# A change to a kernel

A Trainium2 kernel in Tile. Each change is traced through the code before it is run; then its result is given, and at the end why.

## The inputs

From the reference program:

~~~python
D_MODEL = 1024
BATCH = 1
SEQ = 4096
DEPTH = 1
D_MIX = D_MODEL
NORM_EPS = 1e-6
GLA_HEADS = 4
GLA_DK = 64
GLA_DV = 128
GLA_KW = GLA_HEADS * GLA_DK
GLA_VW = GLA_HEADS * GLA_DV
GLA_GATE_RANK = 16
GLA_TAU = 16.0
GLA_CHUNK = 64
RWKV_HEAD = 64
RWKV_W = D_MIX - GLA_VW
RWKV_HEADS = RWKV_W // RWKV_HEAD
RWKV_DECAY_RANK = 64
RWKV_A_RANK = 64
RWKV_GN_EPS = 64e-5
GLA_SPLITS = (GLA_KW, GLA_KW, GLA_VW, GLA_GATE_RANK, GLA_VW)
RWKV_SHIFT_SPLITS = (RWKV_W, RWKV_W, RWKV_W, RWKV_DECAY_RANK, RWKV_A_RANK)
GLA_IN = sum(GLA_SPLITS)
RWKV_SHIFT_W = sum(RWKV_SHIFT_SPLITS)
RWKV_IN = RWKV_SHIFT_W + RWKV_W
IN_WIDTH = GLA_IN + RWKV_IN
kernel_name = "hymba_gla_rwkv7_hybrid"
_drawn_inputs = setup_inputs
def setup_inputs(seed: int = 0) -> dict:
    key = jax.random.key(seed)
    ks = jax.random.split(key, 20)
    n = jax.random.normal
    L = DEPTH
    return {
        "x": n(ks[0], (BATCH, SEQ, D_MODEL), jnp.float32),
        "norm_w": 1.0 + 0.05 * n(ks[1], (L, D_MODEL), jnp.float32),
        "w_in": n(ks[2], (L, D_MODEL, IN_WIDTH), jnp.float32) * D_MODEL ** -0.5,
        "gla_gate_up": n(ks[3], (L, GLA_GATE_RANK, GLA_KW), jnp.float32) * GLA_GATE_RANK ** -0.5,
        "gla_gate_bias": 0.1 * n(ks[4], (L, GLA_KW), jnp.float32),
        "gla_norm_w": 1.0 + 0.05 * n(ks[5], (L, GLA_DV), jnp.float32),
        "rwkv_mu": jax.random.uniform(ks[6], (L, RWKV_SHIFT_W), jnp.float32),
        "rwkv_w0": jax.random.uniform(ks[7], (L, RWKV_W), jnp.float32, -6.0, -1.0),
        "rwkv_w_up": 0.1 * n(ks[8], (L, RWKV_DECAY_RANK, RWKV_W), jnp.float32),
        "rwkv_a0": 0.1 * n(ks[9], (L, RWKV_W), jnp.float32),
        "rwkv_a_up": 0.1 * n(ks[10], (L, RWKV_A_RANK, RWKV_W), jnp.float32),
        "rwkv_k_k": 0.85 + 0.05 * n(ks[11], (L, RWKV_W), jnp.float32),
        "rwkv_k_a": 1.0 + 0.05 * n(ks[12], (L, RWKV_W), jnp.float32),
        "rwkv_r_k": 0.1 * n(ks[13], (L, RWKV_HEADS, RWKV_HEAD), jnp.float32),
        "rwkv_ln_w": 1.0 + 0.05 * n(ks[14], (L, RWKV_W), jnp.float32),
        "rwkv_ln_b": 0.02 * n(ks[15], (L, RWKV_W), jnp.float32),
        "w_out": n(ks[16], (L, D_MIX, D_MODEL), jnp.float32) * D_MIX ** -0.5,
        "final_norm_w": 1.0 + 0.05 * n(ks[17], (D_MODEL,), jnp.float32),
    }
def setup_inputs(seed=0):
    import zlib
    import numpy as np
    out = dict(_drawn_inputs(seed))
    spreads = {}
    factors = {'gla_gate_bias': 3.511,
     'gla_norm_w': 2.685,
     'rwkv_w_up': 4.182,
     'rwkv_a0': 4.006,
     'rwkv_k_k': 3.057,
     'rwkv_k_a': 2.926,
     'rwkv_ln_w': 3.357,
     'rwkv_ln_b': 7.878}
    for name, (base, spread) in spreads.items():
        noise = np.random.default_rng([zlib.crc32(name.encode()), seed]).standard_normal(out[name].shape)
        drawn = base * np.exp(spread * noise) if base else spread * noise
        out[name] = __import__('jax').numpy.asarray(drawn.astype(out[name].dtype))
    for name, factor in factors.items():
        out[name] = (out[name] * factor).astype(out[name].dtype)
    return out
~~~

## The kernel

This version passes the check below.

~~~python
import math
from contextlib import ExitStack
import concourse.bass as bass
import concourse.tile as tile
from concourse import bass_isa, mybir
from concourse.masks import make_identity
from concourse._compat import with_exitstack
F32 = mybir.dt.float32
F16 = mybir.dt.float16
I32 = mybir.dt.int32
U8 = mybir.dt.uint8
AF = mybir.ActivationFunctionType
ALU = mybir.AluOpType
AX = mybir.AxisListType
PSUM = bass.MemoryType.PSUM
DRAM = bass.MemoryType.DRAM
P = 128
DM = 1024
KT = 8
TB = 512
C = 64
NW = {"r": 4, "g": 3, "o": 2}
NSA = 1
NXR = 2
NEWTON = {"a": "a", "g": "a", "c": "c"}
NM = {"g": 5, "r": 5}
STEP = 4
LAG = 2.3
XL = 0.0
PB = {"inr": 1, "ing": 1, "ino": 1, "ch": 1, "y": 1, "ab": 2, "g": 1}
NC = TB // C
DECAY = math.exp(-0.5)
W_WA = 0
W_R, W_RK, W_RV, W_RG = 1, 5, 9, 13
W_Q, W_K, W_V, W_GG = 17, 19, 21, 25
NWT = 29
PK_MU = 0
PK_W0 = 13
PK_A0 = 17
PK_KK = 21
PK_KA = 25
PK_RK = 29
PK_LW = 33
PK_LB = 37
PK_GB = 41
PK_GN = 43
PK_NW = 44
PK_FN = 52
NPK = 60
CK_BONES = 0
CK_GONES = 32
CK_C64 = 64
CK_MC = 128
CK_MG = 256
CK_SM = 384
CK_GM = 896
NCK = 1408
@with_exitstack
def hymba_kernel(ctx, tc, xT, wt, wg, wo, wua, gup, pk, ck, out):
    nc = tc.nc
    nc.scalar.preload_act_table_set("exp_and_others")
    NT = out.shape[1]
    NB = NT // TB
    one = ctx.enter_context(tc.tile_pool(name="one", bufs=1))
    wp = ctx.enter_context(tc.tile_pool(name="wp", bufs=1))
    big = ctx.enter_context(tc.tile_pool(name="big", bufs=1))
    un = ctx.enter_context(tc.tile_pool(name="un", bufs=1))
    rt = ctx.enter_context(tc.tile_pool(name="rt", bufs=1))
    dr = ctx.enter_context(tc.tile_pool(name="dr", bufs=1, space=DRAM))
    psp = ctx.enter_context(tc.tile_pool(name="psp", bufs=1, space=PSUM))
    TABLES = ("pkt", "scl", "invs", "hinv", "mu_s", "omu_s", "carry", "wosc", "woinv", "gnh")
    now = [0.0]
    streams = []
    ready, used, busy = {}, {}, {}
    def parts(ap):
        if ap.tensor.name.rsplit("_", 1)[0] in TABLES:
            return []
        if ap.space == DRAM:
            return [(ap.tensor.name, 0)]
        a = ap.start_partition()
        return [(ap.tensor.name, h) for h in range(a // 64, (a + ap.shape[0] - 1) // 64 + 1)]
    def place(eng, t, d):
        q = busy.setdefault(eng, [])
        while q and q[0][1] < now[0] - 100:
            q.pop(0)
        i = 0
        for i, (a, e) in enumerate(q):
            if t + d <= a:
                break
            t = max(t, e)
        else:
            i = len(q)
        q.insert(i, (t, t + d))
        return t
    def account(eng, out, ins, d, lag):
        rdy = lambda k: (lambda r: r[0] - 0.1 if r[1] == eng and eng in "VSG" else r[0])(ready.get(k, (0.0, "")))
        t = max([0.0] + [rdy(k) for a in ins for k in parts(a)]
                + [used.get(k, 0.0) for k in parts(out)]
                + [rdy(k) for k in parts(out) if eng != "T"])
        if eng == "T":
            t = max(t, now[0])
            now[0] = t + d
        else:
            t = place(eng, t, d)
        for a in ins:
            for k in parts(a):
                used[k] = max(used.get(k, 0.0), t + d + 0.1)
        for k in parts(out):
            ready[k] = (t + d + lag, eng)
    RATE = {"V": (0.07, 1 / 960), "S": (0.2, 1 / 1400), "G": (0.07, 1.6 / 960)}
    class Engine:
        def __init__(self, name, eng):
            self.name, self.eng = name, eng
        def __getattr__(self, op):
            f = getattr(self.eng, op)
            def call(*a, **kw):
                aps = [x for x in list(a) + list(kw.values()) if isinstance(x, bass.AP)]
                if aps:
                    o, ins = aps[0], aps[1:]
                    n = max(math.prod(x.shape) // max(x.shape[0], 1) for x in aps)
                    if self.name == "T":
                        r = ins[-1] if op == "matmul" else ins[0]
                        n = math.prod(r.shape) // r.shape[0] if op == "matmul" else r.shape[0]
                        account("T", o, ins, n * (4 if r.dtype == F32 else 1) / 2400, 0.25)
                    elif self.name == "D":
                        b = math.prod(o.shape) * (2 if o.dtype == F16 else 4)
                        account("D", o, ins, max(0.06, b / 3.6e5), LAG)
                    else:
                        fix, per = RATE[self.name]
                        account(self.name, o, ins, fix + n * per, 0.2)
                return f(*a, **kw)
            return call
    def after(*what):
        t = 0.0
        for x in what:
            if isinstance(x, tuple):
                r = ring.get((x[0], F32))
                for i in range(x[1] if r else 0):
                    y = r[1][(r[0] + i) % len(r[1])]
                    t = max([t] + [used.get(k, 0.0) for k in parts(y)])
            else:
                t = max([t] + [ready.get(k, (0.0, ""))[0] for k in parts(x)])
        return t
    def spawn(gen, prio):
        streams.append([prio, 0.0, None, gen])
    def run():
        while streams:
            can = [s for s in streams if s[2] is None or s[2]()]
            go = [s for s in can if s[1] <= now[0]]
            if not go:
                now[0] = min(s[1] for s in can)
                continue
            s = min(go, key=lambda s: s[0])
            try:
                y = next(s[3])
            except StopIteration:
                streams.remove(s)
                continue
            s[1], s[2] = (now[0], y) if callable(y) else (y, None)
    V, S, G, T, D = (Engine(n, e) for n, e in (("V", nc.vector), ("S", nc.scalar), ("G", nc.gpsimd), ("T", nc.tensor), ("D", nc.sync)))
    ring = {}
    def sb(pool, shape, dt, tag, bufs=1):
        key = (tag, dt)
        if key not in ring:
            ring[key] = [0, [pool.tile(shape, dt, tag=f"{tag}_{i}", name=f"{tag}_{i}") for i in range(bufs)]]
        r = ring[key]
        t = r[1][r[0] % len(r[1])]
        r[0] += 1
        return t
    def tmp():
        return sb(rt, [P, TB], F32, "xr", NXR)
    f4 = lambda t: t.rearrange("p (c t) -> p c t", c=4)
    f3 = lambda t: t.rearrange("p (c t) -> p c t", c=NC)
    xp = [[sb(big, [P, 2, 2, TB], F16, f"x16_{i}_{k}") for k in range(KT // 2)] for i in range(2)]
    x16 = [[x[k // 2][:, k % 2] for k in range(KT)] for x in xp]
    mfree = {k: [sb(big, [P, TB], F32, f"mg{k}{i}") for i in range(n)] for k, n in NM.items()}
    xfirst = (mfree["g"] + mfree["r"])[:KT]
    wot = lambda: sb(wp, [P, 2, KT, P], F16, "wo", NW["o"])
    for k in range(KT):
        D.dma_start(xfirst[k], xT[P * k:P * k + P, 0:TB])
    pkt = sb(one, [P, NPK], F32, "pkt")
    D.dma_start(pkt, pk)
    bones = sb(one, [P, 32], F32, "bones")
    gones = sb(one, [P, 32], F32, "gones")
    c64 = sb(one, [P, 64], F32, "c64")
    smask = sb(one, [P, TB], U8, "smask")
    gmask = sb(one, [P, TB], U8, "gmask")
    D.dma_start(bones, ck[:, CK_BONES:CK_BONES + 32])
    D.dma_start(gones, ck[:, CK_GONES:CK_GONES + 32])
    D.dma_start(c64, ck[:, CK_C64:CK_C64 + 64])
    for m_, o_ in ((smask, CK_SM), (gmask, CK_GM)):
        mt = tmp()
        D.dma_start(mt, ck[:, o_:o_ + TB])
        V.tensor_copy(m_, mt)
    mtmp = tmp().rearrange("p (a i) -> p a i", a=4)[:, 0:2]
    D.dma_start(mtmp, ck[:, CK_MC:CK_MC + 256].rearrange("p (m i) -> p m i", m=2))
    mc = sb(one, [P, 4, P], U8, "mc")
    mg = sb(one, [P, 4, P], U8, "mg")
    for i in range(4):
        V.tensor_copy(mc[:, i, :], mtmp[:, 0, :])
        V.tensor_copy(mg[:, i, :], mtmp[:, 1, :])
    ident = sb(one, [P, P], F32, "ident")
    make_identity(nc, ident)
    wuat = sb(one, [P, 512], F32, "wuat")
    D.dma_start(wuat, wua)
    gupt = sb(one, [P, 256], F32, "gupt")
    G.memset(gupt, 0.0)
    for g in range(4):
        D.dma_start(gupt[32 * g:32 * g + 16, :], gup)
    half_p = sb(one, [P, 12], F32, "half_p")
    V.tensor_scalar_mul(half_p, pkt[:, PK_W0:PK_W0 + 12], 0.5)
    hka = sb(one, [P, 8], F32, "hka")
    V.tensor_scalar_mul(hka[:, 0:4], pkt[:, PK_KA:PK_KA + 4], 0.5)
    V.tensor_scalar(hka[:, 4:8], pkt[:, PK_KA:PK_KA + 4], -0.5, 1.0, ALU.mult, ALU.add)
    omu = sb(one, [P, 13], F32, "omu")
    V.tensor_scalar(omu, pkt[:, PK_MU:PK_MU + 13], -1.0, 1.0, ALU.mult, ALU.add)
    mu_s = sb(one, [P, 13], F32, "mu_s")
    omu_s = sb(one, [P, 13], F32, "omu_s")
    invs = sb(one, [P, 32], F32, "invs")
    hinv = sb(one, [P, 32], F32, "hinv")
    carry = sb(one, [P, 13], F32, "carry")
    V.memset(carry, 0.0)
    gnh = sb(one, [P, 4], F32, "gnh")
    Sst = [sb(one, [P, 64], F32, f"Sst{p}") for p in range(4)]
    Gst = [sb(one, [P, P], F32, f"Gst{j}") for j in range(2)]
    for t in Sst + Gst:
        G.memset(t, 0.0)
    NBUF = 2
    De = [sb(un, [P, NC, P], F32, f"De{i}") for i in range(NBUF)]
    Do = [sb(un, [P, NC, P], F32, f"Do{i}") for i in range(NBUF)]
    Nb = [sb(un, [P, NC, P], F32, f"Nb{i}") for i in range(NBUF)]
    TT = [sb(un, [P, NC, 64], F32, f"TT{i}") for i in range(NBUF)]
    SC = [sb(un, [P, 4, P], F32, f"SC{i}") for i in range(1)]
    for i in range(NBUF):
        G.memset(De[i], 0.0)
        V.memset(Do[i], 0.0)
        G.memset(Nb[i], 0.0)
        V.memset(TT[i], 0.0)
    G.memset(SC[0], 0.0)
    def pow2(mx, s_out, i_out):
        b = sb(rt, [P, 4], F32, "pw", 4)
        V.tensor_scalar_max(b[:, 0:1], mx, 1e-30)
        V.tensor_scalar(b[:, 1:2].bitcast(I32), b[:, 0:1].bitcast(I32), 0x7F800000, None, ALU.bitwise_and)
        V.tensor_scalar(s_out.bitcast(I32), b[:, 1:2].bitcast(I32), -1.0, float(268 << 23), ALU.mult, ALU.add)
        V.tensor_scalar(i_out.bitcast(I32), b[:, 1:2].bitcast(I32), float(-(14 << 23)), None, ALU.add)
    def absmax_scale(src, s_out, i_out):
        m = sb(rt, [P, 2], F32, "am", 4)
        V.tensor_reduce(m[:, 0:1], src, op=ALU.max, axis=AX.XY if len(src.shape) == 3 else AX.X, apply_absolute_value=True)
        G.partition_all_reduce(m[:, 1:2], m[:, 0:1], P, bass_isa.ReduceOp.absmax)
        pow2(m[:, 1:2], s_out, i_out)
    raws = [xp[1][i].rearrange("p k a t -> p (k a t)").bitcast(F32).rearrange("p (k t) -> p k t", k=KT) for i in range(4)]
    hls = [wot(), wot()]
    wdr = [dr.tile([2, P, KT, P], F16, tag=f"wdr{i}", name=f"wdr{i}") for i in range(NWT + KT)]
    wgs = sb(one, [P, 2, KT, 32], F16, "wgs")
    scl = sb(one, [P, 40], F32, "scl")
    wosc = sb(one, [P, KT], F32, "wosc")
    woinv = sb(one, [P, KT], F32, "woinv")
    nwx = sb(one, [P, 10], F32, "nwx")
    split_done = set()
    def split(src, sc, h, l):
        S.activation(h, src, AF.Copy, scale=sc)
        V.scalar_tensor_tensor(l, src, sc, h, ALU.mult, ALU.subtract)
    def get_w(i, st="g"):
        if i not in split_done:
            yield lambda: i in split_done
        if st == "o":
            if done["W"] < NWT + KT:
                yield lambda: done["W"] == NWT + KT
            w = wot()
            w = [w[:, 0], w[:, 1]]
        else:
            w = [sb(wp, [P, KT, P], F16, "w" + st, NW[st]) for _ in range(2)]
        for a in range(2):
            D.dma_start(w[a], wdr[i][a])
        return w
    def load_raw(n, i):
        D.dma_start(raws[n % 4], wt[i] if i < NWT else wo[i - NWT])
    def split_w(n, i):
        raw, hl = raws[n % 4], hls[n % 2]
        if i >= NWT:
            k = i - NWT
            absmax_scale(raw, wosc[:, k:k + 1], woinv[:, k:k + 1])
            split(raw, wosc[:, k:k + 1], hl[:, 0], hl[:, 1])
        else:
            iv = invs[:, i:i + 1]
            absmax_scale(raw, scl[:, i:i + 1], iv)
            split(raw, scl[:, i:i + 1], hl[:, 0], hl[:, 1])
            V.tensor_scalar(iv, iv, nwx[:, 9:10], 0.125 if W_Q <= i < W_K else 1.0, ALU.mult, ALU.mult)
            if W_R <= i < W_RG or i == W_WA:
                j = i - 1 if i else 12
                V.tensor_tensor(mu_s[:, j:j + 1], pkt[:, j:j + 1], iv, ALU.mult)
                V.tensor_tensor(omu_s[:, j:j + 1], omu[:, j:j + 1], iv, ALU.mult)
            elif i >= W_GG or W_RG <= i < W_Q:
                V.tensor_scalar_mul(hinv[:, i:i + 1], iv, 0.5)
                if i >= W_GG:
                    h = i - W_GG
                    V.tensor_tensor(gnh[:, h:h + 1], hinv[:, i:i + 1], pkt[:, PK_GN:PK_GN + 1], ALU.mult)
        D.dma_start(wdr[i].rearrange("a p k t -> p a (k t)"), hl.rearrange("p a k t -> p a (k t)"))
        split_done.add(i)
        done["W"] += 1
    def w_order():
        a = [W_WA] + [w + p for p in range(4) for w in (W_RK, W_R, W_RV, W_RG)]
        g = [x for j in range(2) for x in (W_K + j, W_Q + j, W_V + 2 * j, W_V + 2 * j + 1, W_GG + 2 * j, W_GG + 2 * j + 1)]
        o = []
        while a or g:
            o += a[:3] + g[:2]
            a, g = a[3:], g[2:]
        return o + [NWT + n for n in range(KT)]
    def newton(src, mul, add, mx, st):
        v = sb(rt, [P, P], F32, "nv" + NEWTON[st])
        y = sb(rt, [P, P], F32, "ny" + st)
        t = sb(rt, [P, P], F32, "nt" + NEWTON[st])
        if mx is not None:
            V.tensor_scalar_max(v, src, mx)
        else:
            V.tensor_scalar(v, src, mul, add, ALU.mult, ALU.add)
        V.tensor_scalar(t.bitcast(I32), v.bitcast(I32), 1, None, ALU.logical_shift_right)
        V.tensor_scalar(y.bitcast(I32), t.bitcast(I32), -1.0, float(0x5F1FFFF9), ALU.mult, ALU.add)
        for a, c in ((-0.703952253, 1.681913948), (-0.5, 1.5000003)):
            V.tensor_tensor(t, y, y, ALU.mult)
            V.scalar_tensor_tensor(t, t, a, v, ALU.mult, ALU.mult)
            V.scalar_tensor_tensor(y, t, c, y, ALU.add, ALU.mult)
        return y
    def stat_mm(ps, ones, src):
        for g in range(4):
            T.matmul(ps[32 * g:32 * g + 32, 0:P], lhsT=ones, rhs=src[:, P * g:P * g + P], start=True, stop=True)
    def bcast(rows, heads, o, st):
        d = sb(dr, [heads, 4, P], F32, "bcd" + st, 2)
        if heads == 2:
            D.dma_start(d.rearrange("h g t -> g h t"), rows[0:P:16])
        else:
            D.dma_start(d[0], rows[0:P:32])
        n = P // heads
        D.dma_start(o, d.rearrange("h g t -> h (g t)").unsqueeze(1).broadcast_to((heads, n, TB)))
    def pbank(tag):
        return sb(psp, [P, TB], F32, tag, PB[tag])
    def x_block(b):
        acc = sb(rt, [P, TB], F32, "xacc")
        for k in range(KT):
            xr = sb(rt, [P, TB], F32, "xr", NXR)
            if b > 0:
                D.dma_start(xr, xT[P * k:P * k + P, TB * b:TB * b + TB])
            x = xr if b > 0 else xfirst[k]
            if k == 0:
                S.activation(acc, x, AF.Square)
            else:
                S.activation(xr, x, AF.Square)
                (G if b > 0 else V).tensor_tensor(acc, acc, xr, ALU.add)
        yield after(acc, ("ino", 1))
        ps = pbank("ino")
        stat_mm(ps, gones, acc)
        y = newton(ps[:, 0:P], 1.0 / DM, 1e-6, None, "g")
        rb = sb(rt, [P, TB], F32, "xacc")
        bcast(y, 1, rb, "x")
        xs = x16[b % 2]
        for k in range(KT):
            if b > 0:
                t = sb(rt, [P, TB], F32, "xr", NXR)
                D.dma_start(t, xT[P * k:P * k + P, TB * b:TB * b + TB])
            else:
                t = xfirst[k]
            V.scalar_tensor_tensor(t, t, nwx[:, k:k + 1], rb, ALU.mult, ALU.mult)
            S.copy(xs[k][:, 0, :], t)
            V.tensor_tensor(xs[k][:, 1, :], t, xs[k][:, 0, :], ALU.subtract)
        yield now[0]
    def proj(w, xs, st="g"):
        yield after(w[0], xs[STEP - 1], ("in" + st, 1))
        ps = pbank("in" + st)
        for n, (a, c) in enumerate(((0, 0), (0, 1), (1, 0))):
            for k in range(KT):
                if k % STEP == 0 and n + k > 0:
                    yield after(w[a], xs[k + STEP - 1])
                T.matmul(ps, lhsT=w[a][:, k, :], rhs=xs[k][:, c, :], start=(n == 0 and k == 0), stop=(n == 2 and k == KT - 1))
        return ps
    def shift(ps, j, o):
        a = sb(rt, [P, TB + 1], F32, "sa", NSA)
        S.copy(a[:, 0:1], carry[:, j:j + 1])
        S.activation(a[:, 1:TB + 1], ps, AF.Copy, scale=mu_s[:, j:j + 1])
        V.scalar_tensor_tensor(o, ps, omu_s[:, j:j + 1], a[:, 0:TB], ALU.mult, ALU.add)
        S.copy(carry[:, j:j + 1], a[:, TB:TB + 1])
        return o
    lo, hi = slice(0, 64), slice(64, 128)
    def rwkv_ab(u, p, b, xs, WA):
        de, do, nb, tt = De[u % NBUF], Do[u % NBUF], Nb[u % NBUF], TT[u % NBUF]
        cs_ = slice(P * p, P * p + P)
        tA = lambda tag, n=1: sb(rt, [P, TB], F32, tag, n)
        rk = shift((yield from proj((yield from get_w(W_RK + p, "r")), xs, "r")), 4 + p, tA("rk"))
        rn = tA("rn")
        S.activation(rn, rk, AF.Square, scale=pkt[:, PK_KK + p:PK_KK + p + 1])
        yield after(("ab", 1))
        pz = pbank("ab")
        T.matmul(pz, lhsT=wuat[0:64, cs_], rhs=WA[0:64, :], start=True, stop=True)
        E = tA("E")
        S.activation(E, pz, AF.Tanh, scale=0.5, bias=half_p[:, p:p + 1])
        G.tensor_scalar(E, E, 0.5, 0.5, ALU.mult, ALU.add)
        V.tensor_tensor_scan(E, smask, E, 0.0, ALU.mult, ALU.add)
        EP = sb(rt, [P, NC, C + 1], F32, "EP", 1)
        G.memset(EP[:, :, 0:1], 1.0)
        S.activation(EP[:, :, 1:C + 1], f3(E), AF.Exp, scale=-DECAY)
        S.activation(E, E, AF.Exp, scale=DECAY)
        EM = f3(E)
        PC = sb(rt, [P, NC, 1], F32, "PC", 3)
        V.tensor_copy(PC, EP[:, :, C:C + 1])
        yield after(("ab", 1))
        pa = pbank("ab")
        T.matmul(pa, lhsT=wuat[64:128, cs_], rhs=WA[64:128, :], start=True, stop=True)
        ta = tA("ta")
        S.activation(ta, pa, AF.Tanh, scale=0.5, bias=half_p[:, 4 + p:5 + p])
        kf = tA("kf")
        G.tensor_scalar(kf, ta, hka[:, p:p + 1], hka[:, 4 + p:5 + p], ALU.mult, ALU.add)
        V.tensor_tensor(kf, kf, rk, ALU.mult)
        yield after(rn, ("ab", 1))
        pst = pbank("ab")
        stat_mm(pst, bones, rn)
        bcast(newton(pst[:, 0:P], None, None, 1e-24, "a"), 2, rn, "a")
        V.scalar_tensor_tensor(rn, rk, pkt[:, PK_KK + p:PK_KK + p + 1], rn, ALU.mult, ALU.mult)
        V.scalar_tensor_tensor(ta, ta, 1.0, rn, ALU.add, ALU.mult)
        r = shift((yield from proj((yield from get_w(W_R + p, "r")), xs, "r")), p, tA("r"))
        bk = sb(un, [P, NC, P], F32, "bk", 2)
        yield lambda: done["C"] >= u - 1
        for q_, d_ in ((lo, de), (hi, do)):
            V.tensor_tensor(d_[q_, :, 64:128], f3(r)[q_], EP[q_, :, 1:C + 1], ALU.mult)
        for q_, ob, ok in ((lo, lo, hi), (hi, hi, lo)):
            V.tensor_tensor(bk[q_, :, ok], f3(kf)[q_], EM[q_], ALU.mult)
        V.scalar_tensor_tensor(r, r, pkt[:, PK_RK + p:PK_RK + p + 1], kf, ALU.mult, ALU.mult)
        for q_, d_ in ((lo, de), (hi, do)):
            V.tensor_tensor(d_[q_, :, 0:64], f3(rn)[q_], EP[q_, :, 0:C], ALU.mult)
        for q_, ob, ok in ((lo, lo, hi), (hi, hi, lo)):
            V.scalar_tensor_tensor(bk[q_, :, ob], f3(ta)[q_], -0.5, EM[q_], ALU.mult, ALU.mult)
        v = shift((yield from proj((yield from get_w(W_RV + p, "r")), xs, "r")), 8 + p, tA("v"))
        yield after(r, ("ab", 1))
        pst = pbank("ab")
        stat_mm(pst, bones, r)
        brow = sb(rt, [P, P], F32, "brow", 1)
        S.copy(brow, pst[:, 0:P])
        bv = tA("bv", 2)
        bcast(brow, 2, bv, "b")
        V.tensor_tensor(bv, bv, v, ALU.mult)
        yield after(bk, de, do, ("ab", 2))
        for c0 in range(0, NC, 4):
            pe = f4(pbank("ab"))
            po = f4(pbank("ab"))
            for i in range(4):
                T.matmul(pe[:, i, :], lhsT=bk[0:64, c0 + i, :], rhs=de[0:64, c0 + i, :], start=True, stop=True)
                T.matmul(po[:, i, :], lhsT=bk[64:128, c0 + i, :], rhs=do[64:128, c0 + i, :], start=True, stop=True)
            cc = slice(c0, c0 + 4)
            V.copy_predicated(nb[0:64, cc, :], mc[0:64], pe[0:64])
            V.copy_predicated(nb[64:128, cc, :], mc[64:128], po[64:128])
            V.copy_predicated(de[64:128, cc, :], mc[64:128], pe[64:128])
            V.copy_predicated(do[0:64, cc, :], mc[0:64], po[0:64])
            yield after(("ab", 2))
        F = sb(rt, [P, 1024], F32, "f4", 1).rearrange("p (k t) -> p k t", k=32)
        nd = sb(dr, [4, NC, 32, 32], F32, "nd", 2)
        for q in range(4):
            h = 32 * (q % 2)
            D.dma_start(nd[q].rearrange("c j i -> j c i"), nb[32 * q:32 * q + 32, :, h:h + 32])
        D.dma_start(F, nd.rearrange("q c j i -> (q c) (j i)").unsqueeze(0).broadcast_to((4, 32, 1024)))
        Tc = sb(rt, [P, 8, 32], F32, "Tc", 1)
        tm = sb(rt, [P, 8, 32], F32, "tm", 1)
        G.memset(Tc, 0.0)
        for g in range(4):
            G.memset(Tc[32 * g:32 * g + 32].rearrange("p m i -> p (m i)")[:, g:256:36], 1.0)
        for j in range(31):
            m, w = j // 4 + 1, 31 - j
            G.tensor_tensor(tm[:, :m, :w], Tc[:, :m, j:j + 1].broadcast_to((P, m, w)),
                            F[:, j:j + 1, j + 1:].broadcast_to((P, m, w)), ALU.mult)
            G.tensor_tensor(Tc[:, :m, j + 1:], Tc[:, :m, j + 1:], tm[:, :m, :w], ALU.add)
        td = sb(dr, [8, 4, 32, 32], F32, "td", 2)
        for g in range(4):
            D.dma_start(td[:, g].rearrange("m q i -> q m i"), Tc[32 * g:32 * g + 32])
        for q in range(4):
            h = 32 * (q % 2)
            D.dma_start(tt[32 * q:32 * q + 32, :, h:h + 32],
                              td[:, :, NC * q:NC * q + NC].rearrange("m g c i -> (m g) c i"))
        for c0 in range(0, NC, 4):
            yield after(("ab", 1))
            pt = f4(pbank("ab"))
            for i in range(4):
                T.transpose(pt[:, i, :], bk[:, c0 + i, :], ident)
            S.copy(bk[:, c0:c0 + 4, :], pt)
        yield after(v, ("ab", 1))
        sv = sb(un, [P, NC, 2, 64], F32, "sv", 2)
        pv = pbank("ab").rearrange("p (c t) -> p c t", c=NC)
        for c in range(NC):
            t_ = slice(C * c, C * c + C)
            T.matmul(pv[64:128, c, :], lhsT=v[0:64, t_], rhs=c64[0:64, :], start=True, stop=True)
            T.matmul(pv[0:64, c, :], lhsT=v[64:128, t_], rhs=c64[64:128, :], start=True, stop=True)
        S.copy(sv[64:128, :, 0, :], pv[64:128])
        S.copy(sv[0:64, :, 1, :], pv[0:64])
        i = W_RG + p
        pg = yield from proj((yield from get_w(i, "r")), xs, "r")
        tg = tA("rgs", 2)
        S.activation(tg, pg, AF.Tanh, scale=hinv[:, i:i + 1])
        V.scalar_tensor_tensor(tg, tg, 1.0, pg, ALU.add, ALU.mult)
        units[u] = (de, do, nb, tt, sv, bk, PC, bv, tg)
        done["A"] += 1
    def rwkv_c(p, b, mgt, st_):
        de, do, nb, tt, sv, bkt, PC, bv, tg = st_
        Ta = sb(rt, [P, NC, 32], F32, "Ta", 1)
        Vs = sb(rt, [P, NC, 32], F32, "Vs", 1)
        yield after(tt, nb)
        for q0 in (0, 64):
            V.transpose(Ta[q0:q0 + 32], tt[q0:q0 + 32, :, 0:32])
        yield after(Ta, ("y", 1))
        pl = pbank("y").rearrange("p (a c t) -> p a c t", a=2, c=NC)
        for c in range(NC):
            for q0 in (0, 64):
                T.matmul(pl[q0 + 32:q0 + 64, 0, c, :], lhsT=nb[q0:q0 + 32, c, 32:64], rhs=Ta[q0:q0 + 32, c, :],
                         start=True, stop=True)
        for q0 in (0, 64):
            V.tensor_copy(Vs[q0 + 32:q0 + 64], pl[q0 + 32:q0 + 64, 0])
        yield after(Vs)
        for c in range(NC):
            for q0 in (0, 64):
                T.matmul(pl[q0:q0 + 32, 1, c, :], lhsT=Vs[q0 + 32:q0 + 64, c, :], rhs=tt[q0 + 32:q0 + 64, c, 32:64],
                         start=True, stop=True)
        for q0 in (0, 64):
            S.copy(tt[q0:q0 + 32, :, 32:64], pl[q0:q0 + 32, 1])
        yield after(tt, bkt, sv, ("y", 1))
        py = pbank("y").rearrange("p (c t) -> p c t", c=NC)
        st = Sst[p]
        S.copy(sv[0:64, 0, 0, :], st[0:64])
        V.tensor_copy(sv[64:128, 0, 1, :], st[64:128])
        dd = ((lo, de, 0), (hi, do, 1))
        for c in range(NC):
            pc = pbank("ch").rearrange("p (a t) -> p a t", a=8)
            for q_, d_, e in dd:
                T.matmul(pc[q_, 0, :], lhsT=d_[:, c, 0:64], rhs=sv[:, c, e, :], start=True, stop=True)
            us = sb(rt, [P, 64], F32, "us", 2)
            S.copy(us, pc[:, 0, :])
            for q_, d_, e in dd:
                T.matmul(py[q_, c, :], lhsT=sv[:, c, e, :], rhs=d_[:, c, 64:128], start=True, stop=False)
            psd = sb(rt, [P, 64], F32, "psd", 2)
            for q_, d_, e in dd:
                S.activation(psd[q_], sv[q_, c, e, :], AF.Copy, scale=PC[q_, c])
            yield after(us) + XL
            for q_, d_, e in dd:
                T.matmul(pc[q_, 1, :], lhsT=tt[q_, c, :], rhs=us[q_], start=True, stop=True)
            S.copy(sv[lo, c, 0, :], pc[lo, 1, :])
            S.copy(sv[hi, c, 1, :], pc[hi, 1, :])
            yield after(sv) + XL
            for q_, d_, e in dd:
                T.matmul(pc[q_, 2, :], lhsT=bkt[:, c, q_], rhs=sv[:, c, e, :], start=True, stop=True)
            for q_, d_, e in dd:
                T.matmul(py[q_, c, :], lhsT=sv[q_, c, e, :], rhs=nb[q_, c, 64:128], start=False, stop=True)
            for q_, d_, e in dd:
                dst = sv[q_, c + 1, e, :] if c < NC - 1 else st[q_]
                V.scalar_tensor_tensor(dst, pc[q_, 2, :], PC[q_, c], psd[q_], ALU.mult, ALU.add)
            yield after(sv, ("ch", 1)) + XL
        y = sb(rt, [P, TB], F32, "cy")
        rs = sb(rt, [P, TB], F32, "crs")
        S.copy(y, py.rearrange("p c t -> p (c t)"))
        S.activation(rs, y, AF.Square)
        yield after(rs, ("ch", 1))
        pst = pbank("ch")
        stat_mm(pst, bones, rs)
        bcast(newton(pst[:, 0:P], 1.0 / 64, 64e-5, None, "c"), 2, rs, "c")
        V.tensor_tensor(y, y, rs, ALU.mult)
        V.scalar_tensor_tensor(y, y, pkt[:, PK_LW + p:PK_LW + p + 1], bv, ALU.mult, ALU.add)
        i = W_RG + p
        G.tensor_scalar(y, y, pkt[:, PK_LB + p:PK_LB + p + 1], hinv[:, i:i + 1], ALU.add, ALU.mult)
        yield lambda: len(mfree["r"]) > 0
        mgt[4 + p] = mfree["r"].pop(0)
        V.tensor_tensor(mgt[4 + p], y, tg, ALU.mult)
        absmax(mgt, 4 + p)
        done["C"] += 1
    def gla_lr(xs):
        yield after(wgs, xs[KT - 1], ("g", 1))
        pr = pbank("g")
        for n, (a, c) in enumerate(((0, 0), (0, 1), (1, 0))):
            for k in range(2):
                for g in range(4):
                    T.matmul(pr[32 * g:32 * g + 32, :], lhsT=wgs[:, a, 2 * g + k, :], rhs=xs[2 * g + k][:, c, :],
                             start=(n == 0 and k == 0), stop=(n == 2 and k == 1))
                yield now[0]
        glr = sb(rt, [P, TB], F32, "glr")
        S.activation(glr, pr, AF.Copy, scale=invs[:, NWT:NWT + 1])
        return glr
    gla = {}
    def gla_proj(j, b, xs):
        n = 2 * b + j
        tG = lambda tag, n=1: sb(rt, [P, TB], F32, tag, n)
        g = gla[n] = {}
        i = W_K + j
        pkk = yield from proj((yield from get_w(i)), xs)
        yield lambda: done["GE"] > n
        ki = g["ki"] = f4(tG("ki"))
        V.scalar_tensor_tensor(ki, f4(pkk), invs[:, i:i + 1], g["bc"], ALU.mult, ALU.mult)
        i = W_Q + j
        pq = yield from proj((yield from get_w(i)), xs)
        qi = g["qi"] = f4(tG("qi"))
        V.scalar_tensor_tensor(qi, f4(pq), invs[:, i:i + 1], g["ep"], ALU.mult, ALU.mult)
        vt = g["vt"] = sb(un, [P, 4, 2 * P], F32, "vt", 1)
        for m in range(2):
            i = W_V + 2 * j + m
            w = yield from get_w(i)
            yield after(w[0], w[1], ("ing", 1))
            ps = f4(pbank("ing"))
            for t in range(4):
                for m_, (a, c) in enumerate(((0, 0), (0, 1), (1, 0))):
                    for k in range(KT):
                        T.matmul(ps[:, t, :], lhsT=xs[k][:, c, P * t:P * t + P], rhs=w[a][:, k, :],
                                 start=(m_ == 0 and k == 0), stop=(m_ == 2 and k == KT - 1))
                    if t < 3 or m_ < 2:
                        yield now[0]
            S.activation(vt[:, :, P * m:P * m + P], ps, AF.Copy, scale=invs[:, i:i + 1])
        done["GV"] += 1
        for e in range(2):
            i = W_GG + 2 * j + e
            pg = yield from proj((yield from get_w(i)), xs)
            yield lambda: done["GH"] >= 2 * n + e - 1
            tg = g[e] = tG("gg", 2)
            S.activation(tg, pg, AF.Tanh, scale=hinv[:, i:i + 1])
            V.scalar_tensor_tensor(tg, tg, 1.0, pg, ALU.add, ALU.mult)
            done["GG"] += 1
    def gla_pair(j, b, mgt, glr):
        n = 2 * b + j
        tG = lambda tag, n=1: sb(rt, [P, TB], F32, tag, n)
        gb = pkt[:, PK_GB + j:PK_GB + j + 1]
        yield after(glr, ("g", 1))
        pz = pbank("g")
        T.matmul(pz, lhsT=gupt[:, P * j:P * j + P], rhs=glr, start=True, stop=True)
        bc, ep = tG("gbc"), tG("gep")
        V.tensor_scalar(bc, pz, gb, 0.0, ALU.add, ALU.min)
        S.activation(ep, pz, AF.Abs, bias=gb)
        S.activation(ep, ep, AF.Exp, scale=-1.0)
        S.activation(ep, ep, AF.Ln, bias=1.0)
        G.tensor_tensor(bc, bc, ep, ALU.subtract)
        V.tensor_tensor_scan(bc, gmask, bc, 0.0, ALU.mult, ALU.add)
        bc, ep = f4(bc), f4(ep)
        nm = sb(rt, [P, 4, 4], F32, "nm", 2)
        mid = bc[:, :, 63:64].rearrange("p c o -> p (c o)")
        G.tensor_scalar(nm[:, 0], mid, -1.0 / 16, None, ALU.mult)
        G.tensor_scalar(nm[:, 1], mid, 1.0 / 16, None, ALU.mult)
        S.activation(nm[:, 2], mid, AF.Exp, scale=1.0 / 16)
        for c in range(4):
            S.activation(ep[:, c], bc[:, c], AF.Exp, scale=1.0 / 16, bias=nm[:, 0, c:c + 1])
            S.activation(bc[:, c], bc[:, c], AF.Exp, scale=-1.0 / 16, bias=nm[:, 1, c:c + 1])
        V.tensor_copy(nm[:, 3], ep[:, :, P - 1:P].rearrange("p c o -> p (c o)"))
        V.tensor_tensor(nm[:, 2, 1:4], nm[:, 2, 1:4], nm[:, 3, 0:3], ALU.mult)
        yield lambda: n in gla
        g = gla[n]
        g["bc"], g["ep"] = bc, ep
        done["GE"] += 1
        yield lambda: done["GV"] > n
        ki, qi, vt = g["ki"], g["qi"], g["vt"]
        kt, sm = bc, ep
        yield after(ki, ("g", 1))
        pt = f4(pbank("g"))
        for c in range(4):
            T.transpose(pt[:, c, :], ki[:, c, :], ident)
        S.copy(kt, pt)
        yield after(kt, vt, ("g", 1))
        pd = f4(pbank("g"))
        for c in range(4):
            for e in range(2):
                q_ = slice(64 * e, 64 * e + 64)
                T.matmul(pd[q_, c, :], lhsT=kt[:, c, q_], rhs=vt[:, c, P * e:P * e + P], start=True, stop=True)
        gs = Gst[j]
        t = gs
        for c in range(4):
            S.activation(sm[:, c], t, AF.Copy, scale=nm[:, 2, c:c + 1])
            o = sb(rt, [P, P], F32, "gt", 2)
            V.scalar_tensor_tensor(o, t, nm[:, 2, c:c + 1], pd[:, c, :], ALU.mult, ALU.add)
            t = o
        S.activation(gs, t, AF.Copy, scale=nm[:, 3, 3:4])
        for e in range(2):
            h = 2 * j + e
            q_ = slice(64 * e, 64 * e + 64)
            yield after(qi, ki, ("g", 1))
            sc = SC[0]
            pp = f4(pbank("g"))
            for c in range(4):
                T.matmul(pp[:, c, :], lhsT=ki[q_, c, :], rhs=qi[q_, c, :], start=True, stop=True)
            V.copy_predicated(sc, mg, pp)
            yield after(sc, sm, vt, ("g", 1))
            po = f4(pbank("g"))
            for c in range(4):
                T.matmul(po[:, c, :], lhsT=vt[:, c, P * e:P * e + P], rhs=sc[:, c, :], start=True, stop=False)
                T.matmul(po[:, c, :], lhsT=sm[q_, c, :], rhs=qi[q_, c, :], start=False, stop=True)
            o, rs = tG("go"), tG("grs")
            S.copy(o, po.rearrange("p c t -> p (c t)"))
            S.activation(rs, o, AF.Square)
            yield after(rs, ("g", 1))
            pst = pbank("g")
            stat_mm(pst, gones, rs)
            bcast(newton(pst[:, 0:P], 1.0 / P, 1e-6, None, "g"), 1, rs, "g")
            V.scalar_tensor_tensor(o, o, gnh[:, h:h + 1], rs, ALU.mult, ALU.mult)
            yield lambda: len(mfree["g"]) > 0 and done["GG"] > 2 * n + e
            mgt[h] = mfree["g"].pop(0)
            V.tensor_tensor(mgt[h], o, g[e], ALU.mult)
            absmax(mgt, h)
            done["GH"] += 1
        gla.pop(n)
    def absmax(mgt, k):
        V.tensor_reduce(mgt[KT][:, k:k + 1], mgt[k], op=ALU.max, axis=AX.X, apply_absolute_value=True)
    def out_block(b, mgt):
        am = sb(rt, [P, 4], F32, "oam", 2)
        absmax_scale(mgt[KT], am[:, 0:1], am[:, 1:2])
        mh = x16[b % 2]
        for k in range(KT):
            S.activation(mh[k][:, 0, :], mgt[k], AF.Copy, scale=am[:, 0:1])
            V.scalar_tensor_tensor(mh[k][:, 1, :], mgt[k], am[:, 0:1], mh[k][:, 0, :], ALU.mult, ALU.subtract)
        acc = sb(rt, [P, TB], F32, "xacc")
        for n in range(KT):
            w = yield from get_w(NWT + n, "o")
            ps = yield from proj(w, mh, "o")
            iv = sb(rt, [P, 1], F32, "iv", 4)
            V.tensor_tensor(iv, am[:, 1:2], woinv[:, n:n + 1], ALU.mult)
            xr = sb(rt, [P, TB], F32, "xr", NXR)
            D.dma_start(xr, xT[P * n:P * n + P, TB * b:TB * b + TB])
            V.scalar_tensor_tensor(mgt[n], ps, iv, xr, ALU.mult, ALU.add)
            if n == 0:
                S.activation(acc, mgt[n], AF.Square)
            else:
                S.activation(xr, mgt[n], AF.Square)
                G.tensor_tensor(acc, acc, xr, ALU.add)
        yield after(acc, ("ino", 1))
        pst = pbank("ino")
        stat_mm(pst, gones, acc)
        rs = sb(rt, [P, TB], F32, "xacc")
        bcast(newton(pst[:, 0:P], 1.0 / DM, 1e-6, None, "g"), 1, rs, "g")
        for n in range(KT):
            V.scalar_tensor_tensor(mgt[n], mgt[n], pkt[:, PK_FN + n:PK_FN + n + 1], rs, ALU.mult, ALU.mult)
            D.dma_start(out[P * n:P * n + P, TB * b:TB * b + TB], mgt[n])
            mfree["g" if n < 4 else "r"].append(mgt[n])
        yield now[0]
    done = dict.fromkeys(("A", "C", "G", "GE", "GV", "GG", "GH", "O", "X", "W"), 0)
    absmax_scale(pkt[:, PK_NW:PK_NW + KT], nwx[:, 8:9], nwx[:, 9:10])
    V.tensor_scalar(nwx[:, 0:KT], pkt[:, PK_NW:PK_NW + KT], nwx[:, 8:9], 1.0 / 32, ALU.mult, ALU.mult)
    V.tensor_scalar_mul(nwx[:, 9:10], nwx[:, 9:10], 32.0)
    raw = sb(rt, [P, 1024], F32, "f4", 1).rearrange("p (k t) -> p k t", k=KT)[:, :, 0:16]
    D.dma_start(raw, wg)
    iv = invs[:, NWT:NWT + 1]
    absmax_scale(raw, scl[:, NWT:NWT + 1], iv)
    V.tensor_tensor(iv, iv, nwx[:, 9:10], ALU.mult)
    G.memset(wgs, 0.0)
    split(raw, scl[:, NWT:NWT + 1], wgs[:, 0, :, 0:16], wgs[:, 1, :, 0:16])
    units = {}
    mgts = [[None] * KT + [sb(one, [P, KT], F32, f"mxs{b % 3}")] for b in range(NB)]
    def stream_w():
        o = w_order()
        for n in range(4):
            load_raw(n, o[n])
        for n, i in enumerate(o):
            split_w(n, i)
            if n + 4 < len(o):
                load_raw(n + 4, o[n + 4])
            yield after(hls[n % 2])
    def stream_x():
        for b in range(NB):
            yield lambda: done["O"] >= b - 1 and (b == 0 or done["A"] > 4 * b - 4 and done["W"] == NWT + KT)
            yield from x_block(b)
            done["X"] += 1
    def stream_a():
        for b in range(NB):
            yield lambda: done["X"] > b
            xs = x16[b % 2]
            WA = shift((yield from proj((yield from get_w(W_WA, "r")), xs, "r")), 12, sb(rt, [P, TB], F32, "wa"))
            S.activation(WA[0:64, :], WA[0:64, :], AF.Tanh)
            for p in range(4):
                yield from rwkv_ab(4 * b + p, p, b, xs, WA)
    def stream_c():
        for u in range(4 * NB):
            yield lambda: done["A"] > u
            yield from rwkv_c(u % 4, u // 4, mgts[u // 4], units.pop(u))
    def stream_p():
        for b in range(NB):
            yield lambda: done["X"] > b
            for j in range(2):
                yield lambda: done["GH"] >= 4 * b + 2 * j
                yield from gla_proj(j, b, x16[b % 2])
    def stream_g():
        for b in range(NB):
            yield lambda: done["X"] > b
            glr = yield from gla_lr(x16[b % 2])
            for j in range(2):
                yield from gla_pair(j, b, mgts[b], glr)
            done["G"] += 1
    def stream_o():
        for b in range(NB):
            yield lambda: done["C"] >= 4 * b + 4 and done["G"] > b and done["X"] >= min(b + 2, NB)
            yield from out_block(b, mgts[b])
            done["O"] += 1
    with tc.manual_schedule(engines={mybir.EngineType.PE}):
        for prio, gen in enumerate((stream_c(), stream_g(), stream_a(), stream_x(), stream_o(), stream_p(), stream_w())):
            spawn(gen, prio)
        run()
def _layout(d):
    import numpy as np
    f = lambda n: np.asarray(d[n])[0]
    x = np.asarray(d["x"])[0]
    w = f("w_in")
    RW = 1552
    cols = [np.r_[RW + 1536:RW + 1664]]
    for o in (RW, RW + 512, RW + 1024, RW + 1664):
        cols += [np.arange(o + P * p, o + P * p + P) for p in range(4)]
    for o, n in ((0, 2), (256, 2), (512, 4), (1040, 4)):
        cols += [np.arange(o + P * p, o + P * p + P) for p in range(n)]
    kp = lambda a: np.ascontiguousarray(a.reshape(KT, P, a.shape[1]).transpose(1, 0, 2))
    wt = np.stack([kp(w[:, c]) for c in cols])
    wg = kp(w[:, 1024:1040])
    wo = np.stack([kp(f("w_out")[:, P * n:P * n + P]) for n in range(KT)])
    wua = np.concatenate([f("rwkv_w_up"), f("rwkv_a_up")], 0)
    col = lambda a: np.asarray(a).reshape(-1, P).T
    mu = f("rwkv_mu")
    pk = np.concatenate([col(mu[:1536]), col(mu[1536:]), col(f("rwkv_w0")), col(f("rwkv_a0")), col(f("rwkv_k_k")),
                         col(f("rwkv_k_a")), col(f("rwkv_r_k")), col(f("rwkv_ln_w")), col(f("rwkv_ln_b")),
                         col(f("gla_gate_bias")), col(f("gla_norm_w")), col(f("norm_w")),
                         col(d["final_norm_w"])], 1)
    i = np.arange(P)
    ck = np.zeros((P, NCK), np.float32)
    ck[:64, CK_BONES] = 1
    ck[64:, CK_BONES + 16] = 1
    ck[:, CK_GONES] = 1
    ck[:, CK_C64:CK_C64 + 64] = np.tile(np.eye(64) - 1.0 / 64, (2, 1))
    j, t = i[:, None] % 64, np.arange(64)[None]
    ck[:, CK_MC:CK_MC + 64] = t > j
    ck[:, CK_MC + 64:CK_MC + 128] = t >= j
    ck[:, CK_MG:CK_MG + 128] = i[None] >= i[:, None]
    ck[:, CK_SM:CK_SM + TB] = np.arange(TB) % C != 0
    ck[:, CK_GM:CK_GM + TB] = np.arange(TB) % P != 0
    return {"xT": x.T, "wt": wt, "wg": wg, "wo": wo, "wua": wua, "gup": f("gla_gate_up"), "pk": pk, "ck": ck}
def kernel(**inputs):
    import numpy as _np
    import concourse.bacc as _bacc
    import concourse.tile as _tile
    from concourse import mybir as _mybir
    from concourse.bass_utils import run_bass_kernel_spmd as _run
    nc = _bacc.Bacc("TRN2", target_bir_lowering=False, num_devices=1)
    arrays, args = {}, []
    for name, a in _layout(inputs).items():
        a = _np.ascontiguousarray(a)
        arrays[f"in_{name}_dram"] = a
        args.append(nc.dram_tensor(f"in_{name}_dram", a.shape, _mybir.dt.from_np(a.dtype), kind="ExternalInput").ap())
    nt = inputs["x"].shape[1]
    args.append(nc.dram_tensor("out_0_dram", (DM, nt), F32, kind="ExternalOutput").ap())
    with _tile.TileContext(nc, schedule_with_timeline_sim=True) as tc:
        hymba_kernel(tc, *args)
    r = _run(nc, [arrays], core_ids=[0])
    got = r.results[0]["out_0_dram"]
    return _np.ascontiguousarray(got.T)[None]
~~~

## The check

Each version is built for the chip and then run in the instruction-level simulator with its race detector on. The run must end, and the outputs must be finite and agree with the reference within bounds. A version can fail by a data race, a semaphore race, a deadlock, NaN or inf, wrong values, a read of memory that it has not written, or a refusal by the build. The simulator fills memory that was never written with NaN and refuses most reads of bytes that still belong to an earlier tile. Tile gives a tile its slot at its first write; tiles of one tag take their slots in the order in which the code first writes them, while other ready work may be reordered; a deadlock over slots is found when the kernel is built. The race detector takes semaphore waits and drains, with what follows from them, as order. Queue order serves between TensorE's matmuls and transposes, except in the row-tile case below; on another engine it does not order a compute instruction's write after an earlier compute instruction's read, whatever the distance. It also counts as data races, when nothing orders them, two engines on one PSUM bank and 32-partition quadrant, reads included; two matmuls from different row tiles of one tiling mode into one bank and quadrant; and two Pool instructions in which different Q7 cores both read or both write the same 16 partitions, the cores being counted from each operand's start partition. A wait on an engine's compute instruction covers its earlier compute instructions. Most reads of SBUF or PSUM bytes last written under another tensor's name are refused, padding included.

## Change 1, to the kernel above

~~~diff
--- before.py
+++ after.py
@@ -180,6 +180,8 @@
         D.dma_start(xfirst[k], xT[P * k:P * k + P, 0:TB])
     pkt = sb(one, [P, NPK], F32, "pkt")
     D.dma_start(pkt, pk)
+    mc = sb(one, [P, 4, P], U8, "mc")
+    mg = sb(one, [P, 4, P], U8, "mg")
     bones = sb(one, [P, 32], F32, "bones")
     gones = sb(one, [P, 32], F32, "gones")
     c64 = sb(one, [P, 64], F32, "c64")
@@ -188,17 +190,6 @@
     D.dma_start(bones, ck[:, CK_BONES:CK_BONES + 32])
     D.dma_start(gones, ck[:, CK_GONES:CK_GONES + 32])
     D.dma_start(c64, ck[:, CK_C64:CK_C64 + 64])
-    for m_, o_ in ((smask, CK_SM), (gmask, CK_GM)):
-        mt = tmp()
-        D.dma_start(mt, ck[:, o_:o_ + TB])
-        V.tensor_copy(m_, mt)
-    mtmp = tmp().rearrange("p (a i) -> p a i", a=4)[:, 0:2]
-    D.dma_start(mtmp, ck[:, CK_MC:CK_MC + 256].rearrange("p (m i) -> p m i", m=2))
-    mc = sb(one, [P, 4, P], U8, "mc")
-    mg = sb(one, [P, 4, P], U8, "mg")
-    for i in range(4):
-        V.tensor_copy(mc[:, i, :], mtmp[:, 0, :])
-        V.tensor_copy(mg[:, i, :], mtmp[:, 1, :])
     ident = sb(one, [P, P], F32, "ident")
     make_identity(nc, ident)
     wuat = sb(one, [P, 512], F32, "wuat")
@@ -321,9 +312,9 @@
             V.scalar_tensor_tensor(t, t, a, v, ALU.mult, ALU.mult)
             V.scalar_tensor_tensor(y, t, c, y, ALU.add, ALU.mult)
         return y
-    def stat_mm(ps, ones, src):
+    def stat_mm(ps, ones, src, first=True, last=True):
         for g in range(4):
-            T.matmul(ps[32 * g:32 * g + 32, 0:P], lhsT=ones, rhs=src[:, P * g:P * g + P], start=True, stop=True)
+            T.matmul(ps[32 * g:32 * g + 32, 0:P], lhsT=ones, rhs=src[:, P * g:P * g + P], start=first, stop=last)
     def bcast(rows, heads, o, st):
         d = sb(dr, [heads, 4, P], F32, "bcd" + st, 2)
         if heads == 2:
@@ -336,19 +327,25 @@
         return sb(psp, [P, TB], F32, tag, PB[tag])
     def x_block(b):
         acc = sb(rt, [P, TB], F32, "xacc")
+        if b == 0:
+            ps = pbank("ino")
         for k in range(KT):
             xr = sb(rt, [P, TB], F32, "xr", NXR)
             if b > 0:
                 D.dma_start(xr, xT[P * k:P * k + P, TB * b:TB * b + TB])
             x = xr if b > 0 else xfirst[k]
-            if k == 0:
+            if b == 0:
+                S.activation(xr, x, AF.Square)
+                stat_mm(ps, gones, xr, k == 0, k == KT - 1)
+            elif k == 0:
                 S.activation(acc, x, AF.Square)
             else:
                 S.activation(xr, x, AF.Square)
-                (G if b > 0 else V).tensor_tensor(acc, acc, xr, ALU.add)
-        yield after(acc, ("ino", 1))
-        ps = pbank("ino")
-        stat_mm(ps, gones, acc)
+                G.tensor_tensor(acc, acc, xr, ALU.add)
+        if b > 0:
+            yield after(acc, ("ino", 1))
+            ps = pbank("ino")
+            stat_mm(ps, gones, acc)
         y = newton(ps[:, 0:P], 1.0 / DM, 1e-6, None, "g")
         rb = sb(rt, [P, TB], F32, "xacc")
         bcast(y, 1, rb, "x")
@@ -362,6 +359,7 @@
             V.scalar_tensor_tensor(t, t, nwx[:, k:k + 1], rb, ALU.mult, ALU.mult)
             S.copy(xs[k][:, 0, :], t)
             V.tensor_tensor(xs[k][:, 1, :], t, xs[k][:, 0, :], ALU.subtract)
+        done["X0"] += 1
         yield now[0]
     def proj(w, xs, st="g"):
         yield after(w[0], xs[STEP - 1], ("in" + st, 1))
@@ -460,11 +458,12 @@
         G.memset(Tc, 0.0)
         for g in range(4):
             G.memset(Tc[32 * g:32 * g + 32].rearrange("p m i -> p (m i)")[:, g:256:36], 1.0)
+        E = V if u == 4 * NB - 1 else G
         for j in range(31):
             m, w = j // 4 + 1, 31 - j
-            G.tensor_tensor(tm[:, :m, :w], Tc[:, :m, j:j + 1].broadcast_to((P, m, w)),
+            E.tensor_tensor(tm[:, :m, :w], Tc[:, :m, j:j + 1].broadcast_to((P, m, w)),
                             F[:, j:j + 1, j + 1:].broadcast_to((P, m, w)), ALU.mult)
-            G.tensor_tensor(Tc[:, :m, j + 1:], Tc[:, :m, j + 1:], tm[:, :m, :w], ALU.add)
+            E.tensor_tensor(Tc[:, :m, j + 1:], Tc[:, :m, j + 1:], tm[:, :m, :w], ALU.add)
         td = sb(dr, [8, 4, 32, 32], F32, "td", 2)
         for g in range(4):
             D.dma_start(td[:, g].rearrange("m q i -> q m i"), Tc[32 * g:32 * g + 32])
@@ -685,8 +684,8 @@
             pst = pbank("g")
             stat_mm(pst, gones, rs)
             bcast(newton(pst[:, 0:P], 1.0 / P, 1e-6, None, "g"), 1, rs, "g")
+            yield lambda: len(mfree["g"]) > 0 and done["GG"] > 2 * n + e
             V.scalar_tensor_tensor(o, o, gnh[:, h:h + 1], rs, ALU.mult, ALU.mult)
-            yield lambda: len(mfree["g"]) > 0 and done["GG"] > 2 * n + e
             mgt[h] = mfree["g"].pop(0)
             V.tensor_tensor(mgt[h], o, g[e], ALU.mult)
             absmax(mgt, h)
@@ -725,7 +724,7 @@
             D.dma_start(out[P * n:P * n + P, TB * b:TB * b + TB], mgt[n])
             mfree["g" if n < 4 else "r"].append(mgt[n])
         yield now[0]
-    done = dict.fromkeys(("A", "C", "G", "GE", "GV", "GG", "GH", "O", "X", "W"), 0)
+    done = dict.fromkeys(("A", "C", "G", "GE", "GV", "GG", "GH", "O", "X", "X0", "W"), 0)
     absmax_scale(pkt[:, PK_NW:PK_NW + KT], nwx[:, 8:9], nwx[:, 9:10])
     V.tensor_scalar(nwx[:, 0:KT], pkt[:, PK_NW:PK_NW + KT], nwx[:, 8:9], 1.0 / 32, ALU.mult, ALU.mult)
     V.tensor_scalar_mul(nwx[:, 9:10], nwx[:, 9:10], 32.0)
@@ -738,10 +737,22 @@
     split(raw, scl[:, NWT:NWT + 1], wgs[:, 0, :, 0:16], wgs[:, 1, :, 0:16])
     units = {}
     mgts = [[None] * KT + [sb(one, [P, KT], F32, f"mxs{b % 3}")] for b in range(NB)]
+    def masks():
+        for m_, o_ in ((smask, CK_SM), (gmask, CK_GM)):
+            mt = tmp()
+            D.dma_start(mt, ck[:, o_:o_ + TB])
+            V.tensor_copy(m_, mt)
+        mtmp = tmp().rearrange("p (a i) -> p a i", a=4)[:, 0:2]
+        D.dma_start(mtmp, ck[:, CK_MC:CK_MC + 256].rearrange("p (m i) -> p m i", m=2))
+        for i in range(4):
+            V.tensor_copy(mc[:, i, :], mtmp[:, 0, :])
+            V.tensor_copy(mg[:, i, :], mtmp[:, 1, :])
     def stream_w():
         o = w_order()
         for n in range(4):
             load_raw(n, o[n])
+        yield lambda: done["X0"] > 0
+        masks()
         for n, i in enumerate(o):
             split_w(n, i)
             if n + 4 < len(o):
~~~

### Trace

1. The hunks, in order.
- H1: `mc`, `mg` (pool `one`, U8 [128,4,128]) are declared earlier. No write moves here.
- H2: the fills of `smask`, `gmask`, `mc`, `mg` through ring `xr` (2 tiles) leave the preamble.
- H3: `stat_mm` gains `first`, `last` for `start`, `stop`, default True.
- H4: `x_block(0)` squares into `xr` and accumulates 8×4 matmuls in PSUM tag `ino`; `acc` is unused there.
- H5: `done["X0"] += 1` before the last yield of `x_block`.
- H6: in `rwkv_ab`, `E` is rebound to V for u = 31, else G, for the `Tc`/`tm` loop.
- H7: in `gla_pair`, the yield on `mfree`/`GG` moves above the read of `gnh`.
- H8: key `X0` is added to `done`.
- H9: `masks()` is called in `stream_w` after `yield lambda: done["X0"] > 0`, so all `split_w` calls follow it too.

2. H1, H3, H8. `sb` creates each tile once per tag, so the tile set and space are those of before. The other `stat_mm` calls pass three arguments and keep `start=True, stop=True`. `X0` exists before `run()`.

3. H4, accumulation. Can one `start` clear another group's bits? At k=0, g=0..3 write `ps[0:32]`, `[32:64]`, `[64:96]`, `[96:128]`, columns 0:128, with `start=True`. The Trainium skill's page "PSUM — Partial Sum Buffer" states that such a matmul clears the bits of the bank only on the quadrants it writes. M = 32 from `gones` [128,32], so each group owns one quadrant. k=1..7 add on the same columns, and k=7 sets `stop`. No yield lies inside the loop, so no other matmul is traced into `ino` between them. All have K=128, a single row tile. The result is the sum over k and partitions of x², which equals the old sum over `acc`.

4. H4, buffers. `xr` alternates: without the three `tmp()` calls the ring starts at index 0, so k=0 takes `xr_0`, k=1 `xr_1`, k=7 `xr_1`. Each is written by `S.activation(xr, x, AF.Square)` before the matmul reads it. The overwrite at k+2 follows the read of the same tile, a dependency Tile tracks. `acc` and `rb` are the same single tile `xacc_0`, and `bcast(y, 1, rb, "x")` writes it before `V.scalar_tensor_tensor(t, t, nwx..., rb` reads it.

5. Trace order at the start. Priorities: c 0, g 1, a 2, x 3, o 4, p 5, w 6. The streams c, g and a yield lambdas on `done["A"]` or `done["X"]` and block. x yields a lambda that is true for b=0 (`0 >= -1`) and is resumed. With the `after(acc, ...)` yield gone for b=0, it traces the whole of `x_block(0)`, sets X0=1 and yields `now[0]`. It is ready again at once (`s[1] <= now[0]`) and outranks o, p and w. It sets X=1, then blocks on `done["A"] > 0`. At this point `stream_w` has traced nothing, not even `load_raw`.

6. Who runs next? g (priority 1) is released by `done["X"] > 0`. `gla_lr` yields `after(wgs, xs[7], ("g",1))`, the modelled ready time Tx of the last `x16` tile, which lies far beyond `now[0]`. `now[0]` was last set by the final matmul of step 3, and `newton`, two DMAs with LAG 2.3 and the scaling loop follow it. a calls `get_w(W_WA)` and blocks on `i in split_done`. o blocks on `done["C"]`. p passes two lambdas and blocks in `get_w(W_K)`. w then issues four `load_raw` and yields `done["X0"] > 0`, which is true. It is the only ready stream, so `masks()` is traced now.

7. Does any reader of a mask precede `masks()` in trace order? The readers are:
- `smask` in `V.tensor_tensor_scan(E, smask, ...)` and `mc` in `copy_predicated`, both in `rwkv_ab`, behind `get_w` of W_WA and W_RK. These need `split_w`, which follows `masks()`.
- `mg` in `V.copy_predicated(sc, mg, pp)`, behind `done["GV"] > n`, which needs split weights as well.
- `gmask` in `V.tensor_tensor_scan(bc, gmask, ...)`, which needs no split weight. It lies behind `gla_lr`, which sleeps until Tx by step 6. `run` advances `now[0]` only when no stream is ready, and w is ready without a timed yield up to `masks()`.

So all four writes are traced before their readers.

8. `masks()` and ring `xr`. It takes `xr_0`, `xr_1`, `xr_0` (ring counts 8, 9, 10). Each DMA write waits for earlier readers of that tile: the matmuls of k=6 and k=7, then the copy into `smask`. No yield lies inside `masks()`, and `x_block(1)` is gated on `done["W"] == NWT + KT`. `mtmp` covers elements 0:256 of `xr_0`, written by its DMA and read as `mtmp[:, 0, :]` and `mtmp[:, 1, :]`. No other user holds a live value in `xr` across it.

9. Later `split_w`: are scale tables read too early? `invs[:, NWT]` and `wgs` are written in the preamble. `mu_s`, `omu_s`, `invs[:, i]`, `hinv[:, i]` are read after `get_w(i)`, so after `split_w(n, i)`. `raws` alias `xp[1]`, first used as `x16[1]` in block 1, gated on W = 37. `hls` alias the `wo` ring, gated the same way in `get_w(..., "o")`.

10. H7. `gnh[:, h]` is written in `split_w` for i = W_GG + h = 25..28. `done["GG"] > 2n+e` holds only after `gla_proj` has passed `get_w(W_GG + 2j + e)`, so the read now follows the write in trace order. For n=0, e=0 this needs GG ≥ 1, and `gla_proj` needs only `GH >= -1`. For e=1 it needs GG ≥ 2 and `GH >= 0`. No Python cycle forms. Across the yield, `o` (`go`) and `rs` (`grs`) stay live. Those tags appear only in `gla_pair`, which the one stream g runs. The `newton` tiles of kind "g" and `bcdg`, shared with `out_block`, are consumed by `bcast` before the yield.

11. H6. Does rebinding `E` lose the tile? The tile `E` is last named at `EM = f3(E)`. The later uses go through `EM`, in the writes to `bk`, above the new line. After the loop the name is not used. For u = 4·8−1 = 31, VectorE runs j=0 with m=1, w=31, j=15 with m=4, w=16, and j=30 with m=8, w=1, on `Tc` columns up to 31. All operands are SBUF fp32 starting at partition 0, with three-dimensional patterns and zero-step broadcasts. The Trainium skill's page "VectorE: DVE Perf Modes" warns about two SBUF inputs in different quadrants; both start in quadrant 0. It also warns that same-engine read-after-write needs a semaphore. `tm` and `Tc` are pool tiles, for which Tile emits the waits, including from `G.memset(Tc...)` to the first V read. The arithmetic is the same fp32 multiply and add.

12. Build-time deadlock? PE follows trace order under `manual_schedule`, and every dependency points from an earlier traced instruction to a later one. Each tile has its own tag `tag_i`, created once, so no slot is handed between tiles. The emission order shifts, but the `done` gates that protect the rings are unchanged, and X0 is set without needing W.

13. Weighing. No fault was found that holds on the traced schedule. The riskiest new access is the read of `gmask` in `gla_pair`, which has no explicit gate on `masks()`. It is closed by `yield after(wgs, xs[KT - 1], ("g", 1))`, which lets `stream_w` trace `masks()` first. Next in risk is the four-quadrant accumulation in `ino`, closed by `ps[32 * g:32 * g + 32, 0:P]`. A residual risk is a ring reuse exposed by the changed interleaving. The version is expected to pass.

Verdict before the run: it passes the check (chance of passing: 85 in 100).

### Result

The version passed the check.

## Why change 1 passed

A near version read memory that it had not written, or went out of bounds:

~~~text
RuntimeError: Attempt to read data for sbuf tensor gnh_0_140 (id: 43) accessed memory that's uninitialized
~~~

From that version to this one:

~~~diff
--- before.py
+++ after.py
@@ -459,9 +459,10 @@
         for g in range(4):
             G.memset(Tc[32 * g:32 * g + 32].rearrange("p m i -> p (m i)")[:, g:256:36], 1.0)
+        E = V if u == 4 * NB - 1 else G
         for j in range(31):
             m, w = j // 4 + 1, 31 - j
-            G.tensor_tensor(tm[:, :m, :w], Tc[:, :m, j:j + 1].broadcast_to((P, m, w)),
+            E.tensor_tensor(tm[:, :m, :w], Tc[:, :m, j:j + 1].broadcast_to((P, m, w)),
                             F[:, j:j + 1, j + 1:].broadcast_to((P, m, w)), ALU.mult)
-            G.tensor_tensor(Tc[:, :m, j + 1:], Tc[:, :m, j + 1:], tm[:, :m, :w], ALU.add)
+            E.tensor_tensor(Tc[:, :m, j + 1:], Tc[:, :m, j + 1:], tm[:, :m, :w], ALU.add)
         td = sb(dr, [8, 4, 32, 32], F32, "td", 2)
         for g in range(4):
@@ -684,6 +685,6 @@
             stat_mm(pst, gones, rs)
             bcast(newton(pst[:, 0:P], 1.0 / P, 1e-6, None, "g"), 1, rs, "g")
+            yield lambda: len(mfree["g"]) > 0 and done["GG"] > 2 * n + e
             V.scalar_tensor_tensor(o, o, gnh[:, h:h + 1], rs, ALU.mult, ALU.mult)
-            yield lambda: len(mfree["g"]) > 0 and done["GG"] > 2 * n + e
             mgt[h] = mfree["g"].pop(0)
             V.tensor_tensor(mgt[h], o, g[e], ALU.mult)
~~~

The weakest place is the read of `gnh[:, h:h + 1]` in `gla_pair`. Its only writer is `V.tensor_tensor(gnh[:, h:h + 1], hinv[:, i:i + 1], ...)` in `split_w`, for i = 25..28.

The streams are Python generators, so a read can be traced before its writer, and a read traced before its writer gets no dependency on it. `gla_pair` never calls `get_w` for the gate weights. Its earlier gate, `done["GV"] > n`, covers only the K, Q and V weights. In `w_order` for j=0, W_V+1 = 22 is entry 9, while 25 and 26 are entries 13 and 14 (counted from 0).

The near version has the read above `yield lambda: len(mfree["g"]) > 0 and done["GG"] > 2 * n + e`, and its message names `gnh_0_140` as uninitialized. This version moves the yield above the read. `done["GG"]` rises only after `gla_proj` has passed `get_w(W_GG + 2 * j + e)`, which waits for `i in split_done`. That set is filled after the write of `gnh`.

The original passing kernel has the same ungated read. No gate protected it there. Its trace order likely placed those splits before the read by timing alone. With the timed yield `after(acc, ...)` gone from `x_block(0)`, `stream_w` traces every `split_w` only after that block, which likely removed that margin; that step alone was not run.

On a chip. No chip run of this version is shown, and a pass in the simulator leaves that open.

The trace in hindsight. Step 10 decided it: it named the writer of `gnh` for i = 25..28 and the gate `done["GG"] > 2n+e` that puts the read after it. Step 13 ranked `gmask` and the `ino` accumulation as the riskiest places, while the near version's run points to `gnh`. Step 9 checked the tables read after `get_w(i)`, but the trace never linked the delayed `split_w` to the need for H7. The pass settles, for the simulator only, the `gmask` ordering of steps 6 and 7, the quadrant accumulation of step 3 and the ring-reuse doubt of step 13.

To carry over. When a change delays a producer stream in a kernel traced by interleaved generators, list every table that stream writes. Check that each reader in another stream sits below a yield that implies the write, not merely above or near one.
